# A change to a kernel

A Trainium2 kernel in raw Bass. Each change is traced through the code before it is run; then its result is given, and at the end why.

## The inputs

From the reference program:

~~~python
D_MODEL = 1024
BATCH = 1
SEQ = 1024
DEPTH = 2
CHUNK = 64
N_MEM = 256
Q_BLOCK = 128
RMS_EPS = 1e-6
S5_WIDTH = 512
S5_GROUP = 16
S5_GROUPS = S5_WIDTH // S5_GROUP
S5_STATE = 64
S5_DT_MIN = 1e-3
S5_DT_MAX = 1e-1
MLA_HEADS = 8
MLA_NOPE = 64
MLA_ROPE = 32
MLA_QK = MLA_NOPE + MLA_ROPE
MLA_V = 64
MLA_WIDTH = MLA_HEADS * MLA_V
MLA_Q_LORA = 256
MLA_KV_LORA = 128
ROPE_BASE = 10000.0
M2_INNER = 2 * D_MODEL
M2_HEADDIM = 64
M2_HEADS = M2_INNER // M2_HEADDIM
M2_GROUPS = 4
M2_STATE = 128
M2_CONV = 4
M2_CHUNK = 128
M2_CONV_DIM = M2_INNER + 2 * M2_GROUPS * M2_STATE
M2_DT_MIN = 1e-3
M2_DT_MAX = 1e-1
MEM_HEADS = 4
MEM_HD = 128
MEM_WIDTH = MEM_HEADS * MEM_HD
N_EVEN = (DEPTH + 1) // 2
N_ODD = DEPTH // 2
EVEN_SPLITS = (S5_WIDTH, S5_WIDTH, MLA_Q_LORA, MLA_KV_LORA, MLA_ROPE, MLA_WIDTH, MEM_WIDTH, MEM_WIDTH)
EVEN_IN = sum(EVEN_SPLITS)
EVEN_OUT = S5_WIDTH + MLA_WIDTH + MEM_WIDTH
ODD_SPLITS = (M2_INNER, M2_CONV_DIM, M2_HEADS, MEM_WIDTH, MEM_WIDTH)
~~~

The reference program's inputs, by name, type and shape:

~~~text
x: float32 [1, 1024, 1024]
mem: float32 [1, 256, 1024]
positions: int32 [1, 1024]
norm_g: float32 [2, 1024]
mem_norm_g: float32 [2, 1024]
mem_w_kv: float32 [2, 1024, 1024]
mem_q_norm_g: float32 [2, 128]
mem_k_norm_g: float32 [2, 128]
ev_w_in: float32 [1, 1024, 2976]
ev_w_out: float32 [1, 1536, 1024]
s5_a_re: float32 [1, 32, 64]
s5_a_im: float32 [1, 32, 64]
s5_log_dt: float32 [1, 32]
s5_b_re: float32 [1, 32, 64, 16]
s5_b_im: float32 [1, 32, 64, 16]
s5_c_re: float32 [1, 32, 16, 64]
s5_c_im: float32 [1, 32, 16, 64]
s5_d: float32 [1, 512]
s5_glu_w: float32 [1, 512, 512]
s5_glu_b: float32 [1, 512]
mla_q_a_norm_g: float32 [1, 256]
mla_w_uq: float32 [1, 256, 768]
mla_kv_a_norm_g: float32 [1, 128]
mla_w_ukv: float32 [1, 128, 1024]
mla_q_norm_g: float32 [1, 96]
mla_k_norm_g: float32 [1, 96]
od_w_in: float32 [1, 1024, 6176]
od_w_out: float32 [1, 2560, 1024]
m2_conv_w: float32 [1, 4, 3072]
m2_conv_b: float32 [1, 3072]
m2_dt_bias: float32 [1, 32]
m2_a_log: float32 [1, 32]
m2_d: float32 [1, 32]
m2_norm_g: float32 [1, 2048]
~~~

## The kernel

This version passes the check below. Parts that the changes do not touch are left out, as marked.

~~~python
import math
from contextlib import ExitStack
import concourse.bass as bass
import numpy as np
from concourse import mybir
F32 = mybir.dt.float32
F32R = mybir.dt.float32r
I32 = mybir.dt.int32
ALU = mybir.AluOpType
ACT = mybir.ActivationFunctionType
X = mybir.AxisListType.X
P = 128
D = 1024
S = 1024
TT = S // P
# ... lines 16 to 21 left out
SG, SC, SP_, L = 32, 16, 64, 8
NB = S // L
GQ = 8
NQ = SG // GQ
# ... lines 26 to 45 left out
]
class Plan:
    def __init__(self):
        self.n = 0
        self.base = {}
        self.units = []
        self.unit_last = {}
        self.gate_last = {}
        self.att = {}
        for layer in range(2):
            self.jobs(("mT", layer), MT)
            for i, name in enumerate(KV_UNITS):
                self.unit((layer, name), 1)
                for t in (2 * i, 2 * i + 1):
                    self.jobs(("xT", layer, t), 1)
            if layer:
                self.unit((1, "dt"), 1)
            for half in range(2):
                self.unit((layer, f"q{half}"), 2)
                if not half:
                    self.jobs(("kT", layer), 1)
                if layer and not half:
                    self.jobs(("dtT",), 1)
                self.unit((layer, f"zm{half}"), 2)
                self.jobs(("qss", layer, half), 1)
                self.attention(("mem", layer, half))
                if layer and not half:
                    self.jobs(("cs",), 1)
                self.unit((layer, f"om{half}"), TT)
            if layer == 0:
                self.unit((0, "u0"), 2)
                self.unit((0, "u1"), 2)
                for q in range(NQ):
                    self.jobs(("s5", q), 5)
                    self.unit((0, S5_UNITS[q]), 2)
                    self.jobs(("s5y", q), 1)
                self.unit((0, "zb0"), 2)
                self.jobs(("krT",), 1)
# ... lines 84 to 95 stand in the diff
            else:
                self.unit((1, "bc0"), 2)
                for g in range(GRP):
                    for key in (("x", 0), ("x", 1), ("cT", 0), ("x", 2), ("cT", 1), ("x", 3), ("cT", 2),
                                ("cT", 3), ("cT", 4)):
                        self.jobs((key[0], g, key[1]), 1)
                    for n in range(2):
                        self.unit_of_jobs((1, f"xs{g}{n}"), self.base["x", g, 2 * n + 1])
                    for n in range(2):
                        self.unit_of_gates((1, f"z{g}{n}"), 8 * g + 4 * n + 3)
                    self.jobs(("R", g, 0), 1)
                    self.jobs(("CB0", g), 1)
                    for c in range(TT):
                        self.jobs(("Y", g, c), 1)
                        if c < TT - 1:
                            self.jobs(("R", g, c + 1), 1)
                        self.jobs(("SC", g, c), 1)
                    if g < GRP - 1:
                        self.unit((1, f"bc{g + 1}"), 2)
                    for half in range(2):
                        self.jobs(("yT", g, half), TT // 2)
                        self.unit((1, f"oc{g}{half}"), TT)
    def jobs(self, key, count):
        self.base[key] = self.n
        self.n += count
    def unit(self, key, count):
        self.base[key] = self.n
        self.n += count
        self.unit_last[len(self.units)] = self.n - 1
        self.units.append(key)
    def qkv(self, p, t):
        return self.att["mla", p - 1, "QKV", t] if p else self.base["qkv", 0] + t
    def qkt(self, p, n):
        return self.att["mla", p - 1, "QKT", n] if p else self.base["qkT", 0] + n
    def unit_of_jobs(self, key, last):
        self.unit_last[len(self.units)] = last
        self.units.append(key)
    def unit_of_gates(self, key, last):
# ... lines 134 to 169 left out
def build(nc, a, out):
    plan = Plan()
    J = plan.base
    UNIT = {key: n for n, key in enumerate(plan.units)}
    with ExitStack() as ctx:
        arena_base = (nc.sbuf_base + 31) // 32 * 32
        def at(name, offset, shape, dt=F32):
            return nc.alloc_sbuf_tensor_at(name, [P] + list(shape), dt, offset=arena_base + offset)
        KB = 1024
        XTh = at("XTh", 0, [KD, S], F32R)
        XTl = at("XTl", 32 * KB, [KD, S], F32R)
        Wh = [at(f"Wh{i}", (64 + 16 * i) * KB, [UE], F32R) for i in range(2)]
        Wl = [at(f"Wl{i}", (72 + 16 * i) * KB, [UE], F32R) for i in range(2)]
        RAW = at("RAW", 96 * KB, [UE])
        H = at("H", 104 * KB, [TT, D])
        SCR = 136 * KB
        CON = 200 * KB
        def scr(name, kb, shape, dt=F32):
            return at(name, SCR + int(kb * KB), shape, dt)
# ... lines 189 to 219 left out
        Pre = small_at("Pre", [L + 1, SG])
        Pim = small_at("Pim", [L + 1, SG])
# ... lines 222 to 245 left out
        QSQ = scr("QSQ", 8, [2, S])
        ZM = scr("ZM", 16, [TT, UC])
        YTMh = scr("YTMh", 24, [2, S], F32R)
        YTMl = scr("YTMl", 32, [2, S], F32R)
        PM = [scr(f"PM{i}", 40 + i, [NM]) for i in range(2)]
        PTM = [scr(f"PTM{i}", 42 + i, [MT, P]) for i in range(2)]
        YM = [scr(f"YM{i}", 44 + i, [2 * AD]) for i in range(2)]
        UT = scr("UT", 0, [NQ, L, NB])
        U = scr("U", 16, [GQ, NB])
        TM = scr("TM", 20, [GQ, P])
        VA = scr("VA", 24, [GQ, P])
        VB = scr("VB", 28, [GQ, P])
        YB = scr("YB", 24, [GQ, NB])
        RR = scr("RR", 28, [GQ, NB])
        EA = scr("EA", 32, [GQ, P])
        EB = scr("EB", 36, [GQ, P])
        CO = scr("CO", 40, [GQ, NB])
        SI = scr("SI", 44, [GQ, NB])
        G = scr("G", 48, [GQ, 2 * L - 1, SC])
        CAX = scr("CAX", 44, [GQ * (P + SC)])
        CAF = CAX[:, 0:GQ * P].rearrange("p (g m) -> p g m", g=GQ)
        CAD = CAX[:, :].rearrange("p (g x) -> p g x", g=GQ)
        TG = scr("TG", 20, [2 * L - 1, SC])
        R1 = scr("R1", 48, [GQ, NB])
        R2 = scr("R2", 52, [GQ, NB])
        X1 = scr("X1", 56, [SG, SC])
        X2 = scr("X2", 58, [SG, SC])
        CA = scr("CA", 60, [SG, SC])
        CB = scr("CB", 62, [SG, SC])
        B1 = scr("B1", 16, [SG, SC])
        B2 = scr("B2", 18, [SG, SC])
        s5s = {n: scr(f"s5_{n}", 20 + 0.125 * i, [SG]) for i, n in enumerate(
            ("ar", "ai", "dt", "ard", "ang", "mag", "sin", "cos", "den", "nre", "t1", "t2", "fre", "fim",
             "t3", "t4"))}
        XT4 = scr("XT4", 22, [SG, SC])
        GW_ = scr("GW_", 48, [4, 512])
        ZA = at("ZA", 104 * KB, [NQ, L, NB])
        CQH = at("CQH", 120 * KB, [2, S])
# ... lines 284 to 292 stand in the diff
        KRO = small_at("KRO", [TT, ROPE], offset=layer_small)
# ... lines 294 to 300 stand in the diff
        ANG = scr("ANG", 58, [TT, HR])
        ANG2 = scr("ANG2", 58.5, [TT, HR])
        ANG3 = scr("ANG3", 59, [TT, HR])
        POS = scr("POS", 59.5, [TT], I32)
        POSF = scr("POSF", 59.5 + 0.03125, [TT])
        INV = scr("INV", 59.5625, [HR])
        krss = scr("krss", 59.75, [TT])
        lss = scr("lss", 60, [2, TT])
        rsq = scr("rsq", 60.125, [TT])
        rskv = scr("rskv", 60.25, [TT])
        GQB = scr("GQB", 60.5, [QK])
        GKB = scr("GKB", 61, [QK])
        YL = [scr(f"YL{i}", 62 + 0.5 * i, [P]) for i in range(2)]
        QR = at("QR", 0 * KB, [TT, 2, QK])
        KN = at("KN", 6 * KB, [TT, 2, NOPE])
        VL = [at("VL0", 10 * KB, [TT, 2, VD]), scr("VL1", 12, [TT, 2, VD])]
        SQ = at("SQ", 14 * KB, [TT, 2, QK])
        KF = at("KF", 20 * KB, [TT, 2, QK])
        RT = at("RT", 26 * KB, [TT, 2, HR])
        RT2 = at("RT2", 27 * KB, [TT, 2, HR])
        QT = at("QT", 28 * KB, [2, S])
        KT = at("KT", 36 * KB, [2, S])
        PL = [at(f"PL{i}", (44 + 4 * i) * KB, [S]) for i in range(2)]
        PTL = [at(f"PTL{i}", (52 + 4 * i) * KB, [TT, P]) for i in range(2)]
        QKS = scr("QKS", 61.5, [2, TT * 2])
        KRT = scr("KRT", 44, [S])
        YBh = scr("YBh", 44, [S], F32R)
        YBl = scr("YBl", 48, [S], F32R)
        YBh2 = at("YBh2", 60 * KB, [S], F32R)
        YBl2 = scr("YBl2", 52, [S], F32R)
        YTBh = [YBh, YBh2]
        YTBl = [YBl, YBl2]
        XR = [scr(f"XR{i}", 4.125 * i, [CONV - 1 + S]) for i in range(2)]
        XC = [scr("XC0", 8.25, [S]), scr("XC1", 44, [S])]
        ZC = scr("ZC", 0, [TT, GW])
        XM = scr("XM", 16, [TT, GW])
        BT = scr("BT", 32, [S])
        CT = scr("CT", 36, [S])
# ... lines 339 to 406 left out
        ya_ready, ya_hi = sem("ya_ready"), sem("ya_hi")
# ... lines 408 to 410 left out
        wq_ready = sem("wq_ready")
# ... lines 412 to 424 left out
        def drained(j):
            return slot_free[j % NSLOT], j // NSLOT + 1
# ... lines 427 to 441 left out
        pe_sees, act_sees, pool_sees, dve_sees, sp_sees = (Sees() for _ in range(5))
        att_index = {}
        for key in plan.att:
# ... lines 445 to 451 left out
        def _(pe):
# ... lines 453 to 455 left out
            def unit_begin(key):
                pe.wait_ge(w_lo, pe_sees(w_lo))
# ... lines 458 to 488 left out
            def unit_out(key, yts):
                w, j = unit_begin(key)
                wv = [x[:, :].rearrange("p (k n) -> p k n", k=2) for x in w]
                for t in range(TT):
                    acquire(j + t)
                    for half in range(2):
                        for k in range(2):
                            for c, (p, q) in enumerate(TRI3):
                                ins = pe.matmul(slot(j + t)[:, half * 512:half * 512 + 512],
                                                yts[k][p][:, t * P:t * P + P],
                                                wv[q][:, k, half * 512:half * 512 + 512],
                                                start=(k == 0 and c == 0), stop=(k == 1 and c == 2))
                    ins.then_inc(filled(j + t), 1)
# ... lines 502 to 507 left out
            def attention(key, qt, kt, v, p_sb, pt_sb, y_sb, nk, kdim, vd):
                A = att_index[key]
                for step in range(2 * TT + 5):
                    for what, i in attention_steps(step, key):
# ... lines 512 to 535 left out
                        elif what == "QKV":
                            qkv_product(key[1] + 1, i)
                        elif what == "QKT":
                            qkt_turn(key[1] + 1, i)
                        else:
                            pe.wait_ge(yn_ready, pe_sees(yn_ready))
                            transposes(plan.att[key + ("TR", i)],
                                       [y_sb[i % 2][:, f * P:f * P + P] for f in range(2 * vd // P)])
            def qkv_product(p, t):
                j = plan.qkv(p, t)
                acquire(j)
                for k in range(2):
                    pe.matmul(slot(j)[:, 0:2 * QK], CQ[:, k, t * P:t * P + P],
                              WUQ[:, k, p * 2 * QK:(p + 1) * 2 * QK], start=(k == 0), stop=(k == 1))
                ins = pe.matmul(slot(j)[:, 512:768], CKV[:, t * P:t * P + P],
                                WUKV[:, p * 256:(p + 1) * 256], start=True, stop=True)
                ins.then_inc(filled(j), 1)
            def qkt_turn(p, n):
                if n == 0:
                    pe.wait_ge(qk_final, pe_sees(qk_final))
# ... lines 556 to 573 left out
            def mem_part(layer):
                for t in range(MT):
                    pe.wait_ge(xs_ready, pe_sees(xs_ready))
                    transposes(J["mT", layer] + t, [XS[t % 2][:, k * P:k * P + P] for k in range(KD)])
                pe.wait_ge(*drained(J["mT", layer] + MT - 1))
                for i, name in enumerate(KV_UNITS):
                    unit_token((layer, name), tiles=MT, xt=(MTh, MTl), per=MT)
                    for t in (2 * i, 2 * i + 1):
                        pe.wait_ge(xs_ready, pe_sees(xs_ready))
# ... lines 583 to 587 left out
                for half in range(2):
                    unit_feature((layer, f"q{half}"))
                    if not half:
                        pe.wait_ge(km_ready, pe_sees(km_ready))
# ... lines 592 to 599 left out
                    pe.wait_ge(qsq_ready, pe_sees(qsq_ready))
# ... lines 601 to 612 left out
                    if layer and not half:
                        j = J["cs",]
                        pe.wait_ge(dt_ready, pe_sees(dt_ready))
# ... lines 616 to 621 left out
                    unit_out((layer, f"om{half}"), [(YTMh[:, f, :], YTMl[:, f, :]) for f in range(2)])
            pe.wait_ge(consts_in, pe_sees(consts_in, 16))
# ... lines 624 to 626 left out
            for q in range(NQ):
                j = J["s5", q]
                pe.wait_ge(g_ready, pe_sees(g_ready))
                acquire(j)
                for g in range(GQ):
                    ins = pe.transpose(slot(j)[:, g * P:g * P + P],
                                       G[:, g, 0:L, :].rearrange("p s c -> p (s c)"), ident)
                ins.then_inc(filled(j), 1)
                acquire(j + 1)
                for g in range(GQ):
                    ins = pe.matmul(slot(j + 1)[:, 0:(2 * L - 1) * SC], CAF[:, g, :],
# ... lines 638 to 640 left out
                transposes(j + 2, [TG[:, L - 1 - t:2 * L - 1 - t, :].rearrange("p s c -> p (s c)") for t in range(L)])
                pe.wait_ge(*drained(j))
                pe.wait_ge(u_in, pe_sees(u_in, 16 * L))
# ... lines 644 to 653 left out
                else:
                    unit_feature((0, S5_UNITS[q]))
                pe.wait_ge(rin_ready, pe_sees(rin_ready))
                pe.wait_ge(*drained(j + 2))
                jy = J["s5y", q]
                acquire(jy)
                for g in range(GQ):
                    o = slot(jy)[:, g * P:g * P + P]
                    pe.matmul(o, TM[:, g, :], U[:, g, :], start=True, stop=False)
                    pe.matmul(o[:, 1:NB], EA[:, g, :], R1[:, g, 0:NB - 1], start=False, stop=False)
                    ins = pe.matmul(o[:, 1:NB], EB[:, g, :], R2[:, g, 0:NB - 1], start=False, stop=True)
                ins.then_inc(filled(jy), 1)
            unit_token((0, "zb0"))
            pe.wait_ge(krt_ready, pe_sees(krt_ready))
            narrow_turn(J["krT",], KRT, ROPE)
            unit_token((0, "zb1"))
            for _ in range(NQ):
                pe.wait_ge(gelu_done, pe_sees(gelu_done))
            pe.wait_ge(glu_in, pe_sees(glu_in, 16))
            for i in range(NQ):
                j = J["glu",] + i
                acquire(j)
                for c in range(2):
                    for k in range(NQ):
                        ins = pe.matmul(slot(j)[:, c * 512:c * 512 + 512], GW_[:, k, i * P:i * P + P],
                                        UT[:, k, 4 * c:4 * c + 4, :].rearrange("p s k -> p (s k)"),
                                        start=(k == 0), stop=(k == NQ - 1))
                ins.then_inc(filled(j), 1)
            j = J["lss",]
            acquire(j)
            pe.wait_ge(lsq_ready, pe_sees(lsq_ready))
            for t in range(TT):
                for k in range(2):
                    pe.matmul(slot(j)[:, t:t + 1], SQL[:, k, t * P:t * P + P], small["ones"],
                              start=(k == 0), stop=(k == 1))
                ins = pe.matmul(slot(j)[:, TT + t:TT + t + 1], SQL[:, 2, t * P:t * P + P], small["ones"],
                                start=True, stop=True)
            ins.then_inc(filled(j), 1)
# ... lines 692 to 701 stand in the diff
                for n in range(1, 4):
                    pe.wait_ge(*drained(plan.qkt(p, n)))
                attention(("mla", p), lambda h: QT[:, h, :], lambda h: KT[:, h, :],
                          lambda b, h: VL[p % 2][:, b, h, :], PL, PTL, YL, lambda t: t + 1, QK, VD)
                if p % 2:
                    pe.wait_ge(*drained(plan.att["mla", p, "TR", TT - 1]))
                    unit_out((0, f"ob{p // 2}"), [(YTBh[f][:, :], YTBl[f][:, :]) for f in range(2)])
            mem_part(1)
            unit_feature((1, "bc0"))
            def x_job(g, f):
                j = J["x", g, f]
                acquire(j)
                for half in range(2):
                    for k in range(KD):
                        for c, (p, q) in enumerate(TRI3):
                            ins = pe.matmul(slot(j)[:, half * 512:half * 512 + 512],
                                            wv[p][:, k, (f % 2) * P:(f % 2) * P + P],
                                            (XTh, XTl)[q][:, k, half * 512:half * 512 + 512],
                                            start=(k == 0 and c == 0), stop=(k == KD - 1 and c == 2))
                ins.then_inc(filled(j), 1)
            def turn(g, i):
                pe.wait_ge(xc_ready, xc_seen(g, i))
                src = BT if i == 0 else XC[(i - 1) % 2]
                transposes(J["cT", g, i], [src[:, t * P:t * P + P] for t in range(TT)])
            def xc_seen(g, i):
                return 6 * g + (1 if i == 0 else i + 2)
            def z_tile(g, n):
                unit, t = n // TT, n % TT
                m = 8 * g + n // 2
                if n % TT == 0:
                    pe.wait_ge(w_lo, pe_sees(w_lo))
                if n % 2 == 0 and m >= 2:
                    pe.wait_ge(z_free[m % 2], m // 2)
                w = UNIT[1, f"z{g}{unit}"] % 2
                o = PS[:, NSLOT, (m % 2) * 512 + (n % 2) * UC:(m % 2) * 512 + (n % 2 + 1) * UC]
                wz = [x[w][:, :].rearrange("p (k n) -> p k n", k=KD) for x in (Wh, Wl)]
                for k in range(KD):
                    for c, (p, q) in enumerate(TRI3):
# ... lines 740 to 753 left out
            for g in range(GRP):
                pe.wait_ge(w_lo, pe_sees(w_lo))
# ... lines 756 to 760 left out
                pe.wait_ge(w_lo, pe_sees(w_lo))
# ... lines 762 to 778 left out
                for c in range(TT):
                    j = J["Y", g, c]
                    acquire(j)
                    if c == 0:
                        pe.wait_ge(hs_ready, pe_sees(hs_ready))
# ... lines 784 to 788 left out
                    pe.wait_ge(xd_ready, pe_sees(xd_ready))
                    pe.wait_ge(m_ready, pe_sees(m_ready))
# ... lines 791 to 796 left out
                    pe.wait_ge(xw_ready, pe_sees(xw_ready))
# ... lines 798 to 806 left out
                for half in range(2):
                    for tp in range(TT // 2):
                        if half == 0:
                            pe.wait_ge(yc_ready, pe_sees(yc_ready, 2))
# ... lines 811 to 814 left out
                    unit_out((1, f"oc{g}{half}"), [(YCh[:, f, :], YCl[:, f, :]) for f in range(2)])
        @block.scalar
        def _(act):
            def f(o, i, func, **kw):
                return act.activation(o, i, func, **kw)
# ... lines 820 to 847 left out
            def qkv_out(p, t):
                j = plan.qkv(p, t)
# ... lines 850 to 951 left out
            f(mag8[:, :], s5s["ard"][:, :], ACT.Exp, scale=float(L)).then_inc(s5_exp, 1)
            trig(s5s["t1"][:, :], s5s["t2"][:, :], s5s["sin"][:, :], s5s["cos"][:, :])
            for n in range(2):
                key = (0, f"u{n}")
                begin(key)
                for i in range(2):
                    act.wait_ge(*full(J[key] + i))
                    f(UT[:, 2 * n + i, :, :].rearrange("p s k -> p k s"),
                           slot(J[key] + i).rearrange("p (k s) -> p k s", s=L), ACT.Copy).then_inc(emptied(J[key] + i), 1)
            for q in range(NQ):
                j = J["s5", q]
                act.wait_ge(*full(j))
                if q:
                    act.wait_ge(ym_out, act_sees(ym_out, 16 * L))
# ... lines 966 to 970 left out
                f(TG[:, :, :].rearrange("p s c -> p (s c)"), slot(j + 1)[:, 0:(2 * L - 1) * SC], ACT.Copy
                  ).then_inc(emptied(j + 1), 1)
                act.wait_ge(*full(j + 2))
                f(TM[:, :, :].rearrange("p g (t c) -> p t g c", c=SC),
                  slot(j + 2).rearrange("p (t g c) -> p t g c", t=L, g=GQ), ACT.Copy).then_inc(emptied(j + 2), 1)
# ... lines 976 to 980 left out
                for i in range(2):
                    ju = J[key] + i
                    act.wait_ge(*full(ju))
                    if q < 2:
                        f(ZA[:, 2 * q + i, :, :].rearrange("p s k -> p k s"),
                          slot(ju).rearrange("p (k s) -> p k s", s=L), ACT.Silu).then_inc(emptied(ju), 1)
                    elif q == 2:
                        f(CQH[:, i, :], slot(ju), ACT.Copy).then_inc(emptied(ju), 1)
                    elif i == 0:
                        f(CKVH[:, :], slot(ju), ACT.Copy).then_inc(emptied(ju), 1)
                    if q and i == 0:
                        act.wait_ge(pre_gelu, act_sees(pre_gelu))
                        f(UT[:, q - 1, :, :], UT[:, q - 1, :, :], ACT.Gelu_apprx_tanh).then_inc(gelu_done, 1)
                    if q == 3 and i == 1:
                        f(KRTH[0:ROPE, :], slot(ju)[0:ROPE, :], ACT.Copy).then_inc(emptied(ju), 1)
                jy = J["s5y", q]
                act.wait_ge(*full(jy))
                f(YB[:, :, :].rearrange("p g m -> p (g m)"), slot(jy), ACT.Copy).then_inc(emptied(jy), 1)
            act.wait_ge(*drained(J[0, "ckv"] + 1))
            f(KRT[0:ROPE, :], KRTH[0:ROPE, :], ACT.Copy).then_inc(krt_ready, 1)
            f(CQ[:, :, :], CQH[:, :, :], ACT.Copy)
            f(CKV[:, :], CKVH[:, :], ACT.Copy).then_inc(cq_ready, 1)
            begin((0, "zb0"))
            act.wait_ge(pre_gelu, act_sees(pre_gelu))
            f(UT[:, NQ - 1, :, :], UT[:, NQ - 1, :, :], ACT.Gelu_apprx_tanh).then_inc(gelu_done, 1)
            act.wait_ge(ym_out, act_sees(ym_out, 16 * L))
            for half in range(2):
                key = (0, f"zb{half}")
                if half:
                    begin(key)
                for i in range(2):
                    act.wait_ge(*full(J[key] + i))
                    f(ZB[:, 4 * i:4 * i + 4, half * UC:half * UC + UC],
                      slot(J[key] + i).rearrange("p (t n) -> p t n", t=4), ACT.Silu).then_inc(emptied(J[key] + i), 1)
                if half == 0:
                    j = J["krT",]
                    act.wait_ge(*full(j))
                    f(KR[:, :, :].rearrange("p t n -> p (t n)"), slot(j)[:, 0:TT * ROPE], ACT.Copy
                      ).then_inc(emptied(j), 1)
                    trig(ANG[:, :, :], ANG3[:, :, :], sinT[:, :, :], cosT[:, :, :])
            begin((0, "oa0"))
            def glu_sigmoid(i):
                j = J["glu",] + i
                act.wait_ge(*full(j))
# ... lines 1025 to 1031 stand in the diff
                glu_sigmoid(i)
                glu_hi(i - 1)
            glu_hi(NQ - 1)
            act.wait_ge(*drained(J["lss",]))
            f(lss[:, :, :], lss[:, :, :], ACT.Sqrt).then_inc(root_ready, 1)
            act.wait_ge(rs_ready, act_sees(rs_ready))
            begin((0, "oa1"))
            for t in range(TT):
                qkv_out(0, t)
            root(QKS[:, :, :])
            for n in range(2):
                qt_out(0, n)
            for p in range(4):
                attention(("mla", p), PL, lambda t: t + 1,
                          lambda t: YTBh[p % 2][:, t * P:t * P + P].unsqueeze(1), 1, PTL)
                if p % 2:
                    begin((0, f"ob{p // 2}"))
            mem_part(1)
            def raw(g, n):
                if n in (0, 2, 4):
                    begin((1, f"bc{g}" if n == 0 else f"xs{g}{n // 2 - 1}"))
                j = J[1, f"bc{g}"] + n if n < 2 else J["x", g, n - 2]
                act.wait_ge(*full(j))
                f(XR[n % 2][:, CONV - 1:], slot(j), ACT.Copy).then_inc(emptied(j), 1)
            def z_out(g, m):
                act.wait_ge(z_full[m % 2], (8 * g + m) // 2 + 1)
                half, t = m // 4, 2 * (m % 4)
                f(ZC[:, t:t + 2, half * UC:half * UC + UC],
                  PS[:, NSLOT, (m % 2) * 512:(m % 2) * 512 + 512].rearrange("p (t n) -> p t n", t=2),
                  ACT.Copy).then_inc(z_free[m % 2], 1)
            raw(0, 0)
            raw(0, 1)
            for g in range(GRP):
                for n in range(6):
                    act.wait_ge(conv_done, act_sees(conv_done))
                    dst = (BT, CT, XC[n % 2])[min(n, 2)]
                    f(dst[:, :], dst[:, :], ACT.Silu).then_inc(xc_ready, 1)
                    if n + 2 < 6:
# ... lines 1070 to 1105 left out
        def _(pool):
            def tt(o, x, y, op=ALU.mult):
                return pool.tensor_tensor(o, x, y, op)
# ... lines 1109 to 1111 left out
            def rotate(x1, x2, c, s, t1, t2):
                step(tt(t1, x1, s))
# ... lines 1114 to 1116 left out
                step(tt(x1, x1, t2, ALU.subtract))
                tt(x2, x2, t1, ALU.add)
            def normed_heads(p):
                pool.wait_ge(*drained(plan.qkv(p, TT - 1)))
# ... lines 1121 to 1140 left out
            def split(n):
                pool.wait_ge(w_hi, pool_sees(w_hi))
                e = UE if unit_cols(plan.units[n]) is None else KD * unit_cols(plan.units[n])
                tt(Wl[n % 2][:, 0:e], RAW[:, 0:e], Wh[n % 2][:, 0:e].bitcast(F32), ALU.subtract).then_inc(w_lo, 1)
# ... lines 1145 to 1151 left out
            for layer in range(2):
# ... lines 1153 to 1160 left out
                if layer == 0:
# ... lines 1162 to 1167 left out
                    for k in range(2):
                        tt(SQL[:, k, :], CQ[:, k, :], CQ[:, k, :])
                    tt(SQL[:, 2, :], CKV[:, :], CKV[:, :]).then_inc(lsq_ready, 1)
                    splits((0, "oa0"))
# ... lines 1172 to 1174 left out
                    pool.tensor_scalar(WUKV[:, :], WUKV[:, :], small["kvag"], None, ALU.mult).then_inc(wq_ready, 1)
                    splits((0, "oa1"))
# ... lines 1177 to 1186 left out
                    if c:
                        pool.wait_ge(*drained(J["SC", g, c - 1]))
                    elif g == 0:
                        pool.wait_ge(dt_done, pool_sees(dt_done))
                    if c or g:
                        pool.wait_ge(t2_used, pool_sees(t2_used))
                    hs = slice(g * HG, g * HG + HG)
                    xv = XM[:, c, :].rearrange("p (h n) -> p h n", h=HG)
                    for o, m, fl in ((XD, dtv[:, c, hs], xd_ready), (XW, wst[:, c, hs], xw_ready),
                                     (T2, dskip[:, hs], t2_ready)):
                        tt(o[:, :].rearrange("p (h n) -> p h n", h=HG), xv,
                                   m.unsqueeze(2).to_broadcast([P, HG, HD])).then_inc(fl, 1)
                    if c == 5:
                        splits((1, f"z{g}1"))
                splits((1, f"oc{g}1"))
        @block.vector
        def _(dve):
            def step(ins):
                ins.then_inc(dve_step, 1)
                dve.wait_ge(dve_step, dve_sees(dve_step))
            def tt(o, x, y, op=ALU.mult):
                return dve.tensor_tensor(o, x, y, op)
            def ts(o, x, s1, op0, s2=None, op1=None):
                return dve.tensor_scalar(o, x, s1, s2, op0, op1) if op1 is not None else \
                    dve.tensor_scalar(o, x, s1, None, op0)
            def lo(j, dst, hi_part, src):
                dve.wait_ge(hi_ready, dve_sees(hi_ready))
                tt(dst, src, hi_part.bitcast(F32), ALU.subtract).then_inc(emptied(j), 1)
            def rroot(x, ss, n):
                ts(x, ss, 1.0 / n, ALU.mult, EPS, ALU.add).then_inc(mean_ready, 1)
                dve.wait_ge(root_ready, dve_sees(root_ready))
                step(dve.reciprocal(x, x))
            def normed(src, t, rs, gain, before):
                if before is not None:
                    dve.wait_ge(*full(before))
                dve.scalar_tensor_tensor(XS[t % 2][:, :], src[:, t, :], rs[:, t:t + 1], gain[:, :],
                                         ALU.mult, ALU.mult).then_inc(xs_ready, 1)
# ... lines 1224 to 1234 stand in the diff
                kss = QKS[:, 1, :].rearrange("p (t h) -> p t h", h=2)
                step(dve.reduce_sum(kss, KF[:, :, :, 0:NOPE], X))
                step(tt(kss, kss, krss[:, :].unsqueeze(2).to_broadcast([P, TT, 2]), ALU.add))
                rroot(QKS[:, :, :], QKS[:, :, :], QK)
                dve.memset(trash[:, 2:3], 0.0).then_inc(qks_ready, 1)
            def kt_out(p, n):
                j = plan.qkt(p, n)
                dve.wait_ge(*full(j))
                c0 = 512 * (n - 2)
                dve.tensor_copy(KT[0:QK, :, c0:c0 + 512].rearrange("p h (t x) -> p t h x", x=P),
                                slot(j)[0:QK, :].rearrange("p (t h x) -> p t h x", t=4, h=2)).then_inc(emptied(j), 1)
            def attention(key, pt_sb, y_sb, z, nk, lo_dst, hi_dst, nf, vd, causal):
                A = att_index[key]
                for st in range(2 * TT + 5):
                    if st == NORM_STEP and key[0] == "mla" and key[1] < 3:
                        head_scales(key[1] + 1)
                    for what, i in attention_steps(st, key):
                        if what == "S":
                            j = plan.att[key + ("S", i)]
                            n = nk(i // 2) * P
                            dve.wait_ge(*full(j))
                            if causal:
                                step(dve.memset(slot(j)[0:64, n - 64:n], -1e30))
                            if i >= 4:
                                dve.wait_ge(*drained(plan.att[key + ("S", i - 4)]))
                            step(dve.reduce_max(nmax[:, i % 4:i % 4 + 1], slot(j)[:, 0:n], X))
                            tt(nbias[:, i % 4:i % 4 + 1], nmax[:, i % 4:i % 4 + 1],
                                               nsc_q[:, i // 2, i % 2:i % 2 + 1]).then_inc(bias_ready, 1)
                        elif what == "PT" and not scalar_turns(key, i):
                            j = plan.att[key + ("PT", i)]
                            n = nk(i // 2) * P
                            dve.wait_ge(*full(j))
                            dve.tensor_copy(pt_sb[i % 2][:, 0:nk(i // 2), :].rearrange("p b n -> p (b n)"),
                                                 slot(j)[:, 0:n]).then_inc(emptied(j), 1)
                        elif what == "PV" and i % 2:
                            t = i // 2
                            dve.wait_ge(*drained(plan.att[key + ("S", i)]))
# ... lines 1272 to 1287 left out
            def step_sizes():
# ... lines 1289 to 1300 left out
                step(ts(DTB[:, :, :], DTB[:, :, :], 1.0, ALU.subtract))
# ... lines 1302 to 1310 left out
            def decays():
# ... lines 1312 to 1317 left out
                tt(c2[2], c2[1], c2[0], ALU.subtract).then_inc(cs_ready, 1)
                dve.wait_ge(decay_ready, dve_sees(decay_ready))
                tt(wst[:, :, :], DTC[:, :, :], dtv[:, :, :]).then_inc(dt_done, 1)
            def mem_part(layer):
# ... lines 1322 to 1351 left out
                for half in range(2):
# ... lines 1353 to 1367 left out
                    add_h((layer, f"om{half}"))
            def reduce_angle(x, turns, c):
                step(ts(turns, x, 1.0 / TWO_PI, ALU.mult, MAGIC, ALU.add))
                step(ts(turns, turns, MAGIC, ALU.subtract))
# ... lines 1372 to 1387 left out
            dve.tensor_copy(z["t1"], z["ang"]).then_inc(ang_ready, 1)
            step(ts(th8[:, :], z["ang"], float(L), ALU.mult))
# ... lines 1390 to 1396 left out
            for n in range(2, L + 1):
                step(tt(z["t1"], Pim[:, n - 1, :], Pim[:, 1, :]))
                step(tt(Pre[:, n, :], Pre[:, n - 1, :], Pre[:, 1, :]))
                step(tt(Pre[:, n, :], Pre[:, n, :], z["t1"], ALU.subtract))
                step(tt(z["t1"], Pre[:, n - 1, :], Pim[:, 1, :]))
                step(tt(Pim[:, n, :], Pim[:, n - 1, :], Pre[:, 1, :]))
                step(tt(Pim[:, n, :], Pim[:, n, :], z["t1"], ALU.add))
            step(tt(z["den"], z["ar"], z["ar"]))
            step(tt(z["t1"], z["ai"], z["ai"]))
            step(tt(z["den"], z["den"], z["t1"], ALU.add))
            step(dve.reciprocal(z["den"], z["den"]))
            step(ts(z["nre"], Pre[:, 1, :], 1.0, ALU.subtract))
            step(tt(z["t1"], z["nre"], z["ar"]))
            step(tt(z["t2"], Pim[:, 1, :], z["ai"]))
            step(tt(z["t1"], z["t1"], z["t2"], ALU.add))
            step(tt(z["fre"], z["t1"], z["den"]))
            step(tt(z["t1"], Pim[:, 1, :], z["ar"]))
            step(tt(z["t2"], z["nre"], z["ai"]))
            step(tt(z["t1"], z["t1"], z["t2"], ALU.subtract))
            step(tt(z["fim"], z["t1"], z["den"]))
# ... lines 1417 to 1424 left out
            tt(X2[:, :, :], X2[:, :, :], XT4[:, :, :], ALU.subtract).then_inc(u_ready, 1)
            dve.wait_ge(u_ready, dve_sees(u_ready))
            four = [P, GQ, L, SC]
# ... lines 1428 to 1432 left out
            for q in range(NQ):
# ... lines 1434 to 1437 left out
                pre, pim = (v[:, L - 1::-1, gs].rearrange("p n g -> p g n").unsqueeze(3).to_broadcast(four)
# ... lines 1439 to 1444 left out
                step(dve.memset(G[:, :, L:, :], 0.0))
                step(tt(G[:, :, 0:L, :], pre, x1))
                tt(G[:, :, 0:L, :], G[:, :, 0:L, :], co, ALU.add).then_inc(g_ready, 1)
# ... lines 1448 to 1453 left out
                step(tt(ea, ea, eb, ALU.subtract))
# ... lines 1455 to 1466 left out
                dve.wait_ge(*full(j + 3))
                v = slot(j + 3).rearrange("p (g m) -> p g m", g=GQ)
                tt(R1[:, :, :], CO[:, :, :], v).then_inc(emptied(j + 3), 1)
                dve.wait_ge(*full(j + 4))
                v = slot(j + 4).rearrange("p (g m) -> p g m", g=GQ)
                tt(R2[:, :, :], SI[:, :, :], v).then_inc(emptied(j + 4), 1)
                dve.wait_ge(*drained(j + 4))
                step(tt(R1[:, :, :], R1[:, :, :], R2[:, :, :], ALU.add))
                for g in range(GQ):
                    ins = dve.tensor_tensor_scan(RR[:, g, :], mag8[:, q * GQ + g:q * GQ + g + 1].to_broadcast([P, NB]),
                                                 R1[:, g, :], 0.0, ALU.mult, ALU.add)
                step(ins)
                step(tt(R1[:, :, :], CO[:, :, :], RR[:, :, :]))
                tt(R2[:, :, :], SI[:, :, :], RR[:, :, :]).then_inc(rin_ready, 1)
                dve.wait_ge(rin_ready, dve_sees(rin_ready))
            def rotate(x1, x2, c, s, t1, t2):
                step(tt(t1, x1, s))
                step(tt(t2, x2, s))
                step(tt(x1, x1, c))
                step(tt(x2, x2, c))
                step(tt(x1, x1, t2, ALU.subtract))
                step(tt(x2, x2, t1, ALU.add))
            skip_term(NQ - 1)
            dve.wait_ge(rope_in, dve_sees(rope_in, 64))
            step(dve.tensor_copy(POSF[:, :], POS[:, :]))
            step(tt(ANG[:, :, :], POSF[:, :].unsqueeze(2).to_broadcast([P, TT, HR]),
                    INV[:, :].unsqueeze(1).to_broadcast([P, TT, HR])))
            reduce_angle(ANG[:, :, :], ANG2[:, :, :], ANG3[:, :, :])
            dve.memset(trash[:, 1:2], 0.0).then_inc(ang_ready, 1)
            dve.wait_ge(trig_ready, dve_sees(trig_ready))
            dve.wait_ge(kr_sq, dve_sees(kr_sq))
            step(dve.reduce_sum(krss[:, :], KRS[:, :, :], X))
            step(tt(KRO[:, :, :], KR[:, :, :], GKB[:, NOPE:QK].unsqueeze(1).to_broadcast([P, TT, ROPE])))
            rotate(KRO[:, :, 0:HR], KRO[:, :, HR:ROPE], cosT[:, :, :], sinT[:, :, :], ANG[:, :, :], ANG2[:, :, :])
            def glu_product(i):
                dve.wait_ge(*drained(J["glu",] + i))
                step(tt(YP[:, i, :], YP[:, i, :], UT[:, i, :, :].rearrange("p s k -> p (s k)")))
# ... lines 1504 to 1512 stand in the diff
            for i in range(1, NQ):
                glu_product(i)
                glu_lo(i - 1)
            glu_lo(NQ - 1)
            j = J["lss",]
            dve.wait_ge(*full(j))
            ts(lss[:, 0, :], slot(j)[:, 0:TT], 1.0 / QL, ALU.mult, EPS, ALU.add)
            ts(lss[:, 1, :], slot(j)[:, TT:2 * TT], 1.0 / KL_, ALU.mult, EPS, ALU.add).then_inc(emptied(j), 1)
            dve.wait_ge(root_ready, dve_sees(root_ready))
# ... lines 1522 to 1530 stand in the diff
                scales(QKS[:, 0, :].rearrange("p (t h) -> p t h", h=2), QK ** -0.5)
                attention(("mla", p), PTL, YL, lambda t: ZB[:, t, p * P:p * P + P], lambda t: t + 1,
                          lambda t: YTBl[p % 2][:, t * P:t * P + P].unsqueeze(1),
                          lambda t: YTBh[p % 2][:, t * P:t * P + P].unsqueeze(1), 1, VD, True)
                if p % 2:
                    add_h((0, f"ob{p // 2}"))
            mem_part(1)
            for x in XR:
                step(dve.memset(x[:, 0:CONV - 1], 0.0))
            for g in range(GRP):
                def turned(i):
                    j = J["cT", g, i]
                    dve.wait_ge(*full(j))
                    dst = BM[:, :, :] if i == 0 else XM[:, :, (i - 1) * P:i * P]
                    dve.tensor_copy(dst, slot(j).rearrange("p (t n) -> p t n", t=TT)).then_inc(emptied(j), 1)
                for n in range(6):
                    tile = (16 + g, 20 + g, 4 * g, 4 * g + 1, 4 * g + 2, 4 * g + 3)[n]
                    dst = (BT, CT, XC[n % 2])[min(n, 2)]
                    x = XR[n % 2]
                    dve.wait_ge(*drained(J[1, f"bc{g}"] + n if n < 2 else J["x", g, n - 2]))
                    if n > 3:
                        turned(n - 3)
                    w = small["convw"][:, CONV * tile:CONV * tile + CONV]
                    step(ts(dst[:, :], x[:, 0:S], w[:, 0:1], ALU.mult, small["convb"][:, tile:tile + 1], ALU.add))
                    for k in range(1, CONV):
                        ins = dve.scalar_tensor_tensor(dst[:, :], x[:, k:k + S], w[:, k:k + 1], dst[:, :],
                                                       ALU.mult, ALU.add)
                        if k < CONV - 1:
                            step(ins)
                    ins.then_inc(conv_done, 1)
                    if n == 3:
                        turned(0)
                dve.memset(HS[:, :], 0.0).then_inc(hs_ready, 1)
                dve.wait_ge(hs_ready, dve_sees(hs_ready))
                turned(3)
                turned(4)
                hs = slice(g * HG, g * HG + HG)
# ... lines 1568 to 1571 left out
                def differences(c):
# ... lines 1573 to 1577 left out
                    tt(MD[:, :, :], MD[:, :, :], csb, ALU.subtract).then_inc(diff_ready, 1)
# ... lines 1579 to 1620 left out
                for half in range(2):
# ... lines 1622 to 1626 left out
                    add_h((1, f"oc{g}{half}"))
        @block.sync
        def _(sp):
# ... lines 1630 to 1670 left out
            for i in range(NQ):
                sp.wait_ge(*drained(J[0, f"u{i // 2}"] + i % 2))
                sp.dma_start(a["u_bounce"][i], UT[:, i, :, :].rearrange("p s k -> p (s k)")).then_inc(u_out, 16)
            sp.wait_ge(u_out, sp_sees(u_out, 16 * NQ))
            sp.wait_ge(u_ready, sp_sees(u_ready))
            def load_u(q):
                ub = a["u_bounce"][q].rearrange("(g c) (s k) -> s c g k", c=SC, s=L)
                for s in range(L):
                    sp.dma_start(U[s * SC:s * SC + SC, :, :], ub[s]).then_inc(u_in, 16)
            load_u(0)
            for q in range(NQ):
                yb = a["y_bounce"][q].rearrange("(g c) (s k) -> s c g k", c=SC, s=L)
                loads(UNIT[0, S5_UNITS[q]] + 1)
                sp.wait_ge(*drained(J["s5y", q]))
                for s in range(L):
                    sp.dma_start(yb[s], YB[s * SC:s * SC + SC, :, :]).then_inc(ym_out, 16)
                if q < NQ - 1:
# ... lines 1688 to 1690 left out
                sp.wait_ge(ym_out, sp_sees(ym_out, 16 * L))
# ... lines 1692 to 1700 left out
            for _ in range(NQ):
                sp.wait_ge(pre_gelu, sp_sees(pre_gelu))
            for t in range(NQ, TT):
                sp.dma_start(H[:, t, :], a["h_bounce"][t * P:t * P + P, :]).then_inc(h_in, 16)
            loads(UNIT[0, "oa1"])
            for t in range(NQ):
# ... lines 1707 to 1731 left out
def unit_source(key, a):
# ... lines 1733 to 1735 left out
    at = EV if layer == 0 else OD
# ... lines 1737 to 1749 left out
    if name[:2] == "oa":
# ... lines 1751 to 1769 left out
def kernel(**inputs):
# ... lines 1771 to 1810 left out
    aps["u_bounce"] = nc.dram_tensor("u_bounce", [NQ, P, S], F32, kind="Internal").ap()
    aps["h_bounce"] = nc.dram_tensor("h_bounce", [S, D], F32, kind="Internal").ap()
    aps["y_bounce"] = nc.dram_tensor("y_bounce", [NQ, P, S], F32, kind="Internal").ap()
# ... lines 1814 to 1817 left out
~~~

## The check

Each version is built for the chip and then run in the instruction-level simulator with its race detector on. The run must end, and the outputs must be finite and agree with the reference within bounds. A version can fail by a data race, a semaphore race, a deadlock, NaN or inf, wrong values, a read of memory that it has not written, or a refusal by the build. The simulator fills memory that was never written with NaN and refuses most reads of bytes that still belong to an earlier tile.

## Change 1, to the kernel above

~~~diff
--- before.py
+++ after.py
@@ -84,12 +84,11 @@
                 self.unit((0, "zb1"), 2)
                 self.jobs(("glu",), NQ)
                 self.jobs(("lss",), 1)
-                for half in range(2):
-                    self.unit((0, f"oa{half}"), TT)
+                self.unit((0, "oa0"), TT)
+                self.jobs(("qkv", 0), TT)
+                self.unit((0, "oa1"), TT)
+                self.jobs(("qkT", 0), 4)
                 for p in range(4):
-                    if p == 0:
-                        self.jobs(("qkv", 0), TT)
-                        self.jobs(("qkT", 0), 4)
                     self.attention(("mla", p))
                     if p % 2:
                         self.unit((0, f"ob{p // 2}"), TT)
@@ -284,9 +283,9 @@
         CKVH = at("CKVH", 128 * KB, [S])
         KRTH = at("KRTH", 132 * KB, [S])
         YIN = at("YIN", 132 * KB, [S])
-        YAh = at("YAh", 0, [NQ, S], F32R)
-        YAl = at("YAl", 16 * KB, [NQ, S], F32R)
-        YP = at("YP", 32 * KB, [NQ, S])
+        YP = at("YP", 12 * KB, [NQ, S])
+        YAh = [at(f"YAh{i}", (28 + 16 * i) * KB, [2, S], F32R) for i in range(2)]
+        YAl = [at(f"YAl{i}", (36 + 16 * i) * KB, [2, S], F32R) for i in range(2)]
         CQ = scr("CQ", 16, [2, S])
         CKV = scr("CKV", 40, [S])
         KR = scr("KR", 63, [TT, ROPE])
@@ -294,7 +293,7 @@
         WUQ = scr("WUQ", 0, [2, MH * QK])
         WUKV = scr("WUKV", 6, [MH * (NOPE + VD)])
         ZB = scr("ZB", 24, [TT, 512])
-        SQL = at("SQL", 48 * KB, [3, S])
+        SQL = at("SQL", 0, [3, S])
         KRS = scr("KRS", 56, [TT, ROPE])
         cosT = scr("cosT", 57, [TT, HR])
         sinT = scr("sinT", 57.5, [TT, HR])
@@ -692,10 +691,11 @@
             for half in range(2):
                 for _ in range(2):
                     pe.wait_ge(ya_ready, pe_sees(ya_ready))
-                unit_out((0, f"oa{half}"), [(YAh[:, 2 * half + f, :], YAl[:, 2 * half + f, :]) for f in range(2)])
-            pe.wait_ge(wq_ready, pe_sees(wq_ready))
-            for t in range(TT):
-                qkv_product(0, t)
+                unit_out((0, f"oa{half}"), [(YAh[half][:, f, :], YAl[half][:, f, :]) for f in range(2)])
+                if half == 0:
+                    pe.wait_ge(wq_ready, pe_sees(wq_ready))
+                    for t in range(TT):
+                        qkv_product(0, t)
             for n in range(4):
                 qkt_turn(0, n)
             for p in range(4):
@@ -1025,7 +1025,7 @@
                 f(YP[:, i, :], slot(j), ACT.Sigmoid, bias=small["glub"][:, i:i + 1]).then_inc(emptied(j), 1)
             def glu_hi(i):
                 act.wait_ge(glu_sig, act_sees(glu_sig))
-                f(YAh[:, i, :].rearrange("p (k s) -> p k s", s=L),
+                f(YAh[i // 2][:, i % 2, :].rearrange("p (k s) -> p k s", s=L),
                   YP[:, i, :].rearrange("p (s k) -> p k s", s=L), ACT.Copy).then_inc(ya_hi, 1)
             glu_sigmoid(0)
             for i in range(1, NQ):
@@ -1224,11 +1224,11 @@
             def norm_lo(j, t, dh, dl):
                 lo(j, dl[:, :, t * P:t * P + P], dh[:, :, t * P:t * P + P],
                    slot(j).rearrange("p (k n) -> p k n", k=KD))
-            def add_h(key):
-                for t in range(TT):
+            def add_h(key, t0=0, t1=TT):
+                for t in range(t0, t1):
                     dve.wait_ge(*full(J[key] + t))
                     tt(H[:, t, :], H[:, t, :], slot(J[key] + t), ALU.add).then_inc(emptied(J[key] + t), 1)
-                dve.wait_ge(*drained(J[key] + TT - 1))
+                dve.wait_ge(*drained(J[key] + t1 - 1))
             def head_scales(p):
                 dve.wait_ge(qsq2_ready, dve_sees(qsq2_ready))
                 step(dve.reduce_sum(QKS[:, 0, :].rearrange("p (t h) -> p t h", h=2), SQ[:, :, :, :], X))
@@ -1504,9 +1504,9 @@
                 tt(YP[:, i, :], YP[:, i, :], ZA[:, i, :, :].rearrange("p s k -> p (s k)")).then_inc(glu_sig, 1)
             def glu_lo(i):
                 dve.wait_ge(ya_hi, dve_sees(ya_hi))
-                tt(YAl[:, i, :].rearrange("p (k s) -> p k s", s=L),
+                tt(YAl[i // 2][:, i % 2, :].rearrange("p (k s) -> p k s", s=L),
                    YP[:, i, :].rearrange("p (s k) -> p k s", s=L),
-                   YAh[:, i, :].bitcast(F32).rearrange("p (k s) -> p k s", s=L), ALU.subtract).then_inc(ya_ready, 1)
+                   YAh[i // 2][:, i % 2, :].bitcast(F32).rearrange("p (k s) -> p k s", s=L), ALU.subtract).then_inc(ya_ready, 1)
             for _ in range(NQ):
                 dve.wait_ge(gelu_done, dve_sees(gelu_done))
             glu_product(0)
@@ -1522,9 +1522,10 @@
             step(dve.reciprocal(rsq[:, :], lss[:, 0, :]))
             dve.reciprocal(rskv[:, :], lss[:, 1, :]).then_inc(rs_ready, 1)
             dve.wait_ge(h_in, dve_sees(h_in, 16 * TT))
-            for half in range(2):
-                add_h((0, f"oa{half}"))
+            add_h((0, "oa0"))
+            add_h((0, "oa1"), 0, 3)
             head_scales(0)
+            add_h((0, "oa1"), 3, TT)
             for n in range(2, 4):
                 kt_out(0, n)
             for p in range(4):
~~~

### Trace

1. The diff, hunk by hunk.
 - Plan: job order becomes `oa0`, `("qkv", 0)`, `oa1`, `("qkT", 0)`. It touches slot numbers and `unit_last`.
 - Addresses: `YP` moves to 12 KB. `YAh` and `YAl` split into two pairs at 28/36 KB and 44/52 KB.
 - `SQL` moves from 48 KB to 0.
 - PE: the wait on `wq_ready` and the eight `qkv_product(0, t)` calls move between the two `unit_out` calls.
 - ACT `glu_hi` and DVE `glu_lo`: indices become `[i // 2][:, i % 2]`.
 - DVE `add_h` gains `t0, t1`; `oa1` is drained as tiles 0..2, then `head_scales(0)`, then tiles 3..7.

2. Plan against PE order. PE issues `unit_out(oa0)` (8 jobs), qkv 0..7, `unit_out(oa1)` (8 jobs), then `qkt_turn(0, 0..3)`. The plan lists the same sequence, with `TT`=8 and 4 for the jobs. `plan.qkv(0, t)` reads `base["qkv", 0] + t`, and that key is still created before attention. `unit_last` of `oa1` is its own eighth job, while unit order is unchanged, so the parity in `Wh[n % 2]` and the order of PE's `w_lo` waits are unchanged.

3. Byte map of the new tiles, per partition. `SQL` is 3·1024·4 = 12 KB, at 0..12. `YP` is 16 KB, at 12..28. `YAh[0]` is 28..36, `YAl[0]` 36..44, `YAh[1]` 44..52, `YAl[1]` 52..60. They are disjoint and end at 60 KB, below `YBh2` (60..64). No total grows. Each `[2, S]` F32R tile is 8 KB, and `unit_out` receives `YAh[half][:, f, :]`, a `[P, 1024]` view as before.

4. Do the new tiles overwrite XTh/XTl while PE still reads them? `YP` is first written by `glu_sigmoid(0)` after `full(glu 0)`. PE reaches glu after zb1, and the Trainium skill's TensorE page says matmuls complete in program order, so the XT reads are finished. `YAh` and `YAl` follow. `SQL` is written by Pool, and its preceding waits are in the left-out lines 1162 to 1167. The old range 48..60 KB was XTl k=4..6; the new one is XTh k=0..2. A zb1 token tile contracts over every k with both halves, so both ranges are live until the last tile. Any ordering that protected the former up to the final job also protects the latter. `cq_ready` alone could not have done so, because ACT raises it before zb0 finishes.

5. Readers and writers inside glu. For i=0, `glu_hi` writes `YAh[0][:,0]`; i=1 gives `[0][:,1]`, i=2 gives `[1][:,0]`, i=3 gives `[1][:,1]`. `glu_lo` uses the same index and waits for `ya_hi` before its subtract and `ya_ready`. PE takes two `ya_ready` per half, so oa0 sees i=0,1 and oa1 sees i=2,3. `YAl[1]` is written before DVE handles lss, yet `SQL` no longer lies under it: PE reads 0..12 KB, untouched by any YA tile.

6. Early qkv output: does it trample live data? `QR` is 0..6 KB, `KN` 6..10, `VL0` 10..14. The first two cover `SQL`. PE's lss matmuls precede qkv 0 on the same in-order queue, and `qkv_out` waits for the job to fill. That closes the `SQL` overlap.

7. `VL0` covers 12..14 of `YP`, whose readers are ACT `glu_hi(3)` and DVE `glu_lo(3)`. qkv no longer follows PE's second pair of `ya_ready` waits. ACT executes `act.wait_ge(rs_ready, ...)` before any `qkv_out(0, t)`. DVE raises `rs_ready` on a reciprocal issued after `glu_lo(3)`, after the lss drain and after `root_ready`. ACT itself waited for the lss drain before its Sqrt. The skill's PSUM page calls ACT and DVE queues strict FIFO. Thus the last YP reads are ordered before the write. `SQ`, `KF`, `RT` and `RT2` (14..28) belong to the head normalisation; Pool's part follows `drained(qkv(0, 7))`, itself produced by those ACT outputs.

8. Later overlaps. `QT` (28..36) and `KT` (36..44) cover `YAh[0]` and `YAl[0]`. They are written after qkT jobs, which follow both oa units on PE. `PL` (44..52) and `PTL` (52..60) cover the second pair and are written after attention scores or transposes fill, later still. These reuses are ordered by a filled PE job.

9. Can `wq_ready` be late enough to deadlock PE? Pool performs `splits((0, "oa0"))`, scales WUQ and WUKV with `.then_inc(wq_ready, 1)`, then `splits((0, "oa1"))`. No earlier PE wait on oa1 work stands before the release. ACT's `begin((0, "oa1"))` reuses the buffer of oa0, whose last job PE issues before qkv 0, and RAW is freed by the oa1 split.

10. Slot drain order. ACT is ready for qkv after `rs_ready` and `begin(oa1)`. DVE raises `rs_ready`, then waits for H and drains oa0, all eight tiles. PE proceeds into qkv as oa0 drains; ACT drains qkv 0..7; PE then fills oa1. DVE drains oa1 tiles 0,1,2 and enters `head_scales(0)`. That waits for `qsq2_ready`, depending on ACT's qkv drains and Pool, not on oa1 tile 3. Its `rroot` waits for ACT's `root(QKS)`, which comes right after the eight qkv outputs. PE may stall on tiles 3..7 until DVE returns, but nothing in head_scales needs PE to move.

11. After head_scales, DVE raises `qks_ready` and drains tiles 3..7. PE reaches `qkt_turn(0, 0)`, waits `qk_final`, and ACT's `qt_out` drains n=0,1 while DVE's `kt_out` drains n=2,3. The chain ends without a cycle.

12. Semaphore counts. `drained(j)` tests `slot_free[j % NSLOT] >= j // NSLOT + 1`. Mixed ACT and DVE drains on one slot are separated by PE's acquire and refill, so each threshold belongs to one job. `add_h(…, 0, 3)` ends with a wait on tile 2's drain, the second call on tile 7's: every H row is added once. `root_ready` still rises first for lss, then for QKS.

13. Forecast. The riskiest new access is ACT writing `VL0` over 12..14 KB of `YP`, and `rs_ready` closes it. The remaining exposure is the unprinted Pool wait before `SQL` and the unprinted SP waits. The printed lines show matching order, disjoint lifetimes and no wait cycle, so a pass is expected.

Verdict before the run: it passes the check (chance of passing: 87 in 100).

### Result

The version passed the check.

## Why change 1 passed

A near version deadlocked:

~~~text
DeadlockException: Deadlock detected!
simulate(): machine quiescent with 54 timeline(s) still parked — deadlock:
  core 0 I-11709: parked on SemWait { wait: SyncWait { sync_type: semaphore, id: 147, ant_name: Some("mean_ready"), wait_mode: sem_ge_imm, wait_value: Some(4), wait_reg: None }, receive_overhead_ns: 8 }
  core 0 I-12897: parked on SemWait { wait: SyncWait { sync_type: semaphore, id: 130, ant_name: Some("qks_ready"), wait_mode: sem_ge_imm, wait_value: Some(1), wait_reg: None }, receive_overhead_ns: 35 }
[cut]
~~~

From that version to this one:

~~~diff
--- before.py
+++ after.py
@@ -1229,5 +1229,5 @@
                     dve.wait_ge(*full(J[key] + t))
                     tt(H[:, t, :], H[:, t, :], slot(J[key] + t), ALU.add).then_inc(emptied(J[key] + t), 1)
-                dve.wait_ge(*drained(J[key] + TT - 1))
+                dve.wait_ge(*drained(J[key] + t1 - 1))
             def head_scales(p):
                 dve.wait_ge(qsq2_ready, dve_sees(qsq2_ready))
~~~

The easiest place to break is the split drain. `add_h((0, "oa1"), 0, 3)` drains tiles 0, 1 and 2 of `oa1`; `head_scales(0)` follows on the same DVE stream, and tiles 3 to 7 come only after it. The closing wait must therefore name the last tile of that call: `dve.wait_ge(*drained(J[key] + t1 - 1))` is tile 2 for the first call and tile 7 for the second.

The near version differs only there, with `J[key] + TT - 1`. Its first call waits for tile 7's drain, which only the later `add_h((0, "oa1"), 3, TT)` issues, further down the stream that is waiting. `head_scales(0)` never starts, so its `rroot` never raises `mean_ready` and its `memset` never raises `qks_ready`. The uncut part of the message shows waits on both parked: `mean_ready` at 4 (likely ACT's `root(QKS[:, :, :])`) and `qks_ready` at 1 (waiter not named). The DVE wait itself is not in the uncut part, so that link is likely.

The rule comes from the code: an in-order instruction stream must not wait for an increment that it issues itself only later. All other printed calls of `add_h` end at `t1=TT`, by default or, in the second `oa1` call, explicitly, and there both wordings agree. The simulator passed this version; no chip run is shown.

The trace in hindsight. The forecast was right. Step 12 decided it: the first call "ends with a wait on tile 2's drain", and steps 10 and 11 follow `head_scales(0)` to its end.

Step 6 is false: "The first two cover `SQL`". `QR` and `KN` cover 0..10 KB; `VL0`, at 10..14, covers the remaining 10..12. Its PE-order argument still reaches those bytes.

Step 7 names the wrong readers: 12..14 KB lies in `YP[:, 0, :]` (12..16 KB), which `glu_hi(0)` and `glu_lo(0)` read, while `glu_hi(3)` and `glu_lo(3)` read `YP[:, 3, :]` at 24..28 KB. The `rs_ready` edge comes after all of these reads, so its conclusion stands.

Steps 4, 6, 7, 9 and 10 rest partly on left-out lines: the waits before `SQL`, the body of `qkv_out`, the Pool heads, the splits and the start of `qsq2_ready`. For this simulated run the pass settles the doubts about Pool's wait before `SQL` and about the SP waits.

To carry over. When a drain loop is split into ranges with other work between them, check that each call's closing wait names the last tile of its own range, and not one that the same in-order stream drains later.
